# A change to a kernel

A Trainium2 kernel in raw Bass. Each change is traced through the code before it is run; then its result is given, and at the end why.

## The inputs

From the reference program:

~~~python
D_MODEL = 2048
BATCH = 1
SEQ = 256
DEPTH = 2
CHUNK = 64
HEAD_DIM = 64
ROPE_THETA = 10000.0
EPS = 1e-6
NEG_INF = -1e30
A_HEADS = 8
A_BACK = 8
REL_CLIP = 128
A_WIDTH = A_HEADS * HEAD_DIM
B_HEADS = 16
B_KV_HEADS = 2
B_GROUP = B_HEADS // B_KV_HEADS
WINDOW = 128
B_BACK = WINDOW // CHUNK - 1
B_WIDTH = B_HEADS * HEAD_DIM
B_KV_WIDTH = B_KV_HEADS * HEAD_DIM
C_HEADS = 4
C_DIM = HEAD_DIM
C_VDIM = 2 * HEAD_DIM
C_WIDTH = C_HEADS * C_VDIM
Q_BLOCK = 128
MIX_WIDTH = A_WIDTH + B_WIDTH + C_WIDTH
IN_COLS = [A_WIDTH, A_WIDTH, A_WIDTH, B_WIDTH, B_KV_WIDTH, B_KV_WIDTH, C_WIDTH, C_WIDTH, C_WIDTH]
IN_WIDTH = sum(IN_COLS)
D_FF = 4 * D_MODEL
kernel_name = "hybrid_chunk_streaming_encoder"
_drawn_inputs = setup_inputs
def setup_inputs(seed: int = 0) -> dict:
    key = jax.random.key(seed)
    ks = jax.random.split(key, 20)
    f32 = jnp.float32
    def nrm(k, shape, scale):
        return jax.random.normal(k, shape, f32) * scale
    def gain(k, shape):
        return 1.0 + 0.02 * jax.random.normal(k, shape, f32)
    L = DEPTH
    return {
        "x": jax.random.normal(ks[0], (BATCH, SEQ, D_MODEL), f32),
        "norm1_g": gain(ks[1], (L, D_MODEL)),
        "w_in": nrm(ks[2], (L, D_MODEL, IN_WIDTH), D_MODEL ** -0.5),
        "a_qnorm_g": gain(ks[3], (L, HEAD_DIM)),
        "a_knorm_g": gain(ks[4], (L, HEAD_DIM)),
        "a_rel_bias": nrm(ks[5], (L, A_HEADS, 2 * REL_CLIP + 1), 0.1),
        "b_qnorm_g": gain(ks[6], (L, HEAD_DIM)),
        "b_knorm_g": gain(ks[7], (L, HEAD_DIM)),
        "b_sinks": nrm(ks[8], (L, B_HEADS), 0.5),
        "c_qnorm_g": gain(ks[9], (L, C_DIM)),
        "c_knorm_g": gain(ks[10], (L, C_DIM)),
        "c_lambda_q1": nrm(ks[11], (L, C_DIM), 0.1),
        "c_lambda_k1": nrm(ks[12], (L, C_DIM), 0.1),
        "c_lambda_q2": nrm(ks[13], (L, C_DIM), 0.1),
        "c_lambda_k2": nrm(ks[14], (L, C_DIM), 0.1),
        "c_subln_g": gain(ks[15], (L, C_VDIM)),
        "w_out": nrm(ks[16], (L, MIX_WIDTH, D_MODEL), MIX_WIDTH ** -0.5),
        "norm2_g": gain(ks[17], (L, D_MODEL)),
        "w_up": nrm(ks[18], (L, D_MODEL, D_FF), D_MODEL ** -0.5),
        "w_down": nrm(ks[19], (L, D_FF, D_MODEL), D_FF ** -0.5),
    }
def setup_inputs(seed=0):
    import zlib
    import numpy as np
    out = dict(_drawn_inputs(seed))
    spreads = {}
    factors = {'norm1_g': 3.223,
     'a_qnorm_g': 8.0,
     'a_knorm_g': 8.0,
     'a_rel_bias': 6.883,
     'b_qnorm_g': 8.0,
     'b_knorm_g': 8.0,
     'b_sinks': 8.0,
     'c_qnorm_g': 5.85,
     'c_knorm_g': 5.398,
     'c_lambda_q1': 4.092,
     'c_lambda_q2': 3.028,
     'c_lambda_k2': 2.67,
     'c_subln_g': 6.217}
    for name, (base, spread) in spreads.items():
        noise = np.random.default_rng([zlib.crc32(name.encode()), seed]).standard_normal(out[name].shape)
        drawn = base * np.exp(spread * noise) if base else spread * noise
        out[name] = __import__('jax').numpy.asarray(drawn.astype(out[name].dtype))
    for name, factor in factors.items():
        out[name] = (out[name] * factor).astype(out[name].dtype)
    return out
~~~

## The kernel

This version passes the check below. Parts that the changes do not touch are left out, as marked.

~~~python
from contextlib import ExitStack
import concourse.bass as bass
import numpy as np
from concourse import mybir
F32 = mybir.dt.float32
F32R = mybir.dt.float32r
I32 = mybir.dt.int32
ALU = mybir.AluOpType
ACT = mybir.ActivationFunctionType
AX_X = mybir.AxisListType.X
P = 128
D = 2048
SEQ = 256
DEPTH = 2
CHUNK = 64
HD = 64
EPS = 1e-6
MASKED = -8e30
RT = SEQ // P
KT = D // P
IN_W = 4352
D_FF = 4 * D
CW = 512
REL = 128
RB = 2 * REL + 1
EXT = 384
PROJ = [("Cq", 2816, 512), ("Ck", 3328, 512), ("Cv", 3840, 512), ("Bkv", 2560, 256), ("Bq0", 1536, 512),
        ("Bq1", 2048, 512), ("Aq", 0, 512), ("Ak", 512, 512), ("Av", 1024, 512)]
NPROJ = len(PROJ)
UPC = 8
QK = [0, 1, 3, 4, 5, 6, 7]
ROPED = [0, 1, 3, 4, 5]
PU = NPROJ * UPC
PAIRS_CB, PAIRS_A = [6, 7, 2, 3, 4, 5], [0, 1]
OUT = ([(c, k) for c in (0, 1) for k in PAIRS_CB] + [(c, k) for k in PAIRS_A for c in (0, 1)]
       + [(c, k) for c in (2, 3) for k in PAIRS_CB + PAIRS_A])
OUT_LAST = {c: PU + max(i for i, u in enumerate(OUT) if u[0] == c) for c in range(4)}
UP0 = PU + len(OUT)
LOOP0 = UP0 + 32
LOOPS, LOOP_UNITS = 3, 64
DOWN3 = LOOP0 + LOOPS * LOOP_UNITS
UNITS = DOWN3 + 32
AHEAD = 4
RAWS = 8
FIRST_LOADS = 4
CHUNKS = NPROJ + 4 + 48
EVICTIONS = [(CHUNKS - 1) // 2, CHUNKS // 2]
LOOP_EVICTIONS = 6
SUMMED_UNITS = list(range(55, 83, 2))
VECTOR_SPLITS = UNITS - len(SUMMED_UNITS)
POOL_SCALES = {61: 6, 69: 7}
JOBS = 32
PAIRS = JOBS // 2
PAIR_AT = {**{25 + 4 * h: h for h in range(4)}, **{49 + 2 * n: 4 + n for n in range(8)}, **{71 + 2 * n: 12 + n for n in range(4)}}
EXPS = {s + 1: n for s, n in PAIR_AT.items()}
COMBINE = {s + 3: n for s, n in PAIR_AT.items() if n < 4}
WEIGHT = {s + 2: n for s, n in PAIR_AT.items() if n >= 4}
FILLS = 28
PROBS_T = {**{s + 5: n for s, n in PAIR_AT.items() if n < 4},
           **{s + 3 + m: 2 * n - 4 + m for s, n in PAIR_AT.items() if n >= 4 for m in range(2)}}
VALUES = {s + (7 if n < 4 else 5): n for s, n in PAIR_AT.items()}
MIXES = len(VALUES)
POST_C = {46: 0, 56: 1}
T_USE = {**{n + 3: ("x1", 5 + n) for n in range(3)}, 14: ("qk", 0, 0), 15: ("qk", 0, 1), 23: ("qk", 1, 0), 24: ("qk", 1, 1),
# ... lines 65 to 73 left out
T_STEPS = sorted(T_USE)
T_NUMBER = {s: n for n, s in enumerate(T_STEPS)}
T_USES = len(T_STEPS)
T_BEFORE = 6
PANEL_STEPS = [s for s in T_STEPS if T_USE[s][0] != "qk"]
PANEL_NUMBER = {s: n for n, s in enumerate(PANEL_STEPS)}
PANELS = len(PANEL_STEPS)
PANELS_BEFORE = 5
PANEL_OF_MIX = {T_USE[s][1]: n for n, s in enumerate(PANEL_STEPS) if T_USE[s][0] == "mixC"}
FIRST_X2 = min(n for n, s in enumerate(PANEL_STEPS) if T_USE[s][0] == "x2")
NORM_AT = {11: (0, 1), 13: (0, 0), 20: (1, 1), 22: (1, 0), 38: (3, 0), 45: (4, 0), 46: (4, 1), 52: (5, 0), 54: (5, 1),
           58: (6, 0), 60: (6, 1), 66: (7, 0), 68: (7, 1)}
NORMS = list(NORM_AT.values())
ROPES = [(0, 0), (1, 0), (3, 0), (3, 1), (4, 0), (4, 1), (5, 0), (5, 1)]
STATS_AT = {8 * c + 7 + 1: c for c in QK}
EARLY_PANELS = [s for s in PANEL_STEPS if s < UPC]
FIRST_HI = {**{s: [s + 3] for s in range(6)}, 6: [9, 10], 7: [11]}
FIRST_SPLITS = {**{s: [s + 2] for s in range(6)}, 6: [8, 9], 7: [10, 11]}
# ... lines 92 to 94 left out
R_G1, R_G2, R_AQ, R_AK, R_SUB, ROWS = 0, 32, 64, 66, 68, 70
C_ID, C_MASK, C_MASKB, C_COS, C_SIN, CONSTS = 0, 128, 384, 640, 704, 768
def seen(j):
    return P + (CHUNK if 8 <= j < 24 else 0)
CONST_COS = P
CONST_SIN, CONST_MASK, CONST_MASKB = CONST_COS + 64, CONST_COS + 128, CONST_COS + 132
ON_CHIP = CONST_MASKB + 4
BIG = 3.0e38
def lam_init(layer):
    return 0.8 - 0.6 * float(np.exp(-0.3 * layer))
def vector_splits(n):
    return n - sum(u < n for u in SUMMED_UNITS)
def before(n, parity):
    return (n - 1) // 2 if parity == 0 else n // 2
def encoder(nc, x_in, norm1_g, w_in, a_qnorm_g, a_knorm_g, a_rel_bias, b_qnorm_g, b_knorm_g, b_sinks, c_qnorm_g,
            c_knorm_g, c_lambda_q1, c_lambda_k1, c_lambda_q2, c_lambda_k2, c_subln_g, w_out, norm2_g, w_up, w_down,
            consts, out):
    with ExitStack() as ctx:
        def sb(name, shape, dt=F32):
            return ctx.enter_context(nc.sbuf_tensor(name, shape, dt))
        def sem(name):
            return ctx.enter_context(nc.semaphore(name))
        x = sb("x", [P, RT, D])
        xt_both = sb("xt", [P, KT, 2, SEQ], F32R)
        xt = [xt_both[:, :, h, :] for h in range(2)]
        ht = [sb(f"ht_{h}", [P, KT, SEQ], F32R) for h in ("hi", "lo")]
        raw_ring = sb("raw_ring", [P, RAWS, 2, CW])
        w_hi = sb("w_hi", [P, AHEAD, 2, CW], F32R)
        w_lo = sb("w_lo", [P, AHEAD, 2, CW], F32R)
# ... lines 124 to 132 left out
        rows = probs_t[0:ROWS, 0, 0:P]
# ... lines 134 to 152 left out
        rstd = sb("rstd", [P, 2, RT])
        psum = ctx.enter_context(nc.psum_tensor("psum", [P, 8, CW], F32))
        ps_t, acc = psum[:, 1, :], psum[:, 2:6, :]
        ps_s, ps_p, ps_v = [psum[:, 6, 0:3 * P], psum[:, 0, 0:3 * P]], psum[:, 7, :], ps_t
        ps_rows = psum[:, 0, :]
        ext_dram = nc.dram_tensor("ext_bias", (DEPTH, 8, EXT), F32, kind="Internal").ap()
        ident = const[:, 0:P]
        start_banks = [acc[:, n, :] for n in range(4)] + [ps_t[:, :]]
        def banks(n):
            return [acc[:, 2 * (n % 2) + r, :] for r in range(RT)] if n else [psum[:, 6, :], psum[:, 7, :]]
        def up_banks(n):
            return psum[:, 4 * (n % 2):4 * (n % 2) + 4, :]
        raw_loaded = [sem(f"raw_loaded{i}") for i in range(RAWS)]
        hi_ready = sem("hi_ready")
# ... lines 167 to 169 left out
        unit_done = sem("unit_done")
        evicted = [sem("evicted0"), sem("evicted1")]
# ... lines 172 to 189 left out
        panel_hi = sem("panel_hi")
        panel_done = sem("panel_done")
# ... lines 192 to 202 left out
        x_loaded = [sem(f"x_loaded{k}") for k in range(8)]
        ident_loaded, g1_loaded, const_loaded, rows_loaded, misc_loaded, rel_loaded, lam_loaded = (
            sem(f"{n}_loaded") for n in ("ident", "g1", "const", "rows", "misc", "rel", "lam"))
        cos_loaded, gains_loaded = sem("cos_loaded"), sem("gains_loaded")
        rows_t = sem("rows_t")
        lam_dot, lam_exp = sem("lam_dot"), sem("lam_exp")
        ext_ready, ext_stored = sem("ext_ready"), sem("ext_stored")
        cur_ready = sem("cur_ready")
        dve_chain, pool_chain = sem("dve_chain"), sem("pool_chain")
        zeroed = sem("zeroed")
        stored = sem("stored")
        row0_done, row0_out = sem("row0_done"), sem("row0_out")
        H_CHUNKS = 16
        class Place:
            def __init__(self, l, i=None):
                self.l, self.i = l, i
            def at(self, per_layer, n, per_turn=0):
                v = self.l * per_layer + n
                return v if self.i is None else v + self.i * per_turn
            def unit(self, u):
                return self.at(UNITS, u, LOOP_UNITS)
            def evictions(self, chunk):
                p = chunk % 2
                return self.at(EVICTIONS[p], before(chunk, p) + 1, LOOP_EVICTIONS)
        def lo_sum_of(pl, u):
            n = SUMMED_UNITS.index(u)
            return lo_summed[n % 2], 16 * pl.at(len(SUMMED_UNITS) // 2, n // 2 + 1)
        def mlp_steps(first, kinds):
            s, n = first, {UP0: 13, LOOP0: 17, DOWN3: 17 + 36}[first]
            for kind in kinds:
# ... lines 233 to 244 left out
        def layer_steps(eng, l, do_mix, do_mlp):
            pl = Place(l)
            for s in range(UP0):
                do_mix(pl, s)
            for st in mlp_steps(UP0, ["up"]):
                do_mlp(pl, *st)
            for i in range(LOOPS):
                for st in mlp_steps(LOOP0, ["down", "up"]):
                    do_mlp(Place(l, i), *st)
            for st in mlp_steps(DOWN3, ["down"]):
                do_mlp(pl, *st)
        def proj_or_out(s):
            if s < PU:
                return s // UPC, s % UPC, PROJ[s // UPC][2]
            c, k = OUT[s - PU]
            return NPROJ + c, k, CW
        def bcast(ap, shape):
            return ap.to_broadcast(shape)
        def late_chunk(s, part, c, k, lag):
            if part == "up":
                if k == lag and c > 0:
                    return c - 1, (c - 1) + (0 if s < LOOP0 else 4)
                return None
            if c == 0 and k == lag:
                return 3, 3 if s < DOWN3 else 3 + 4 * LOOPS
            return None
        def used(pl, s):
            return pl.l < DEPTH - 1 or s < DOWN3
        def load_x(eng, k):
            cols = slice(k * 2 * P, (k + 1) * 2 * P)
            eng.dma_start(x[:, :, cols], x_in[0, :, cols].rearrange("(r p) n -> p r n", p=P)).then_inc(x_loaded[k], 16)
        block = ctx.enter_context(nc.Block())
        @block.sync
        def _(sp):
            def load(pl, u, w, width, offset, cols):
                if u - RAWS in SUMMED_UNITS:
                    sp.wait_ge(*lo_sum_of(pl, u - RAWS))
                else:
                    sp.wait_ge(split_done, pl.at(VECTOR_SPLITS, vector_splits(u - RAWS + 1) + RAWS, LOOP_UNITS))
                sp.dma_start(raw_ring[:, u % RAWS, :, 0:cols],
                             bass.AP(w.tensor, offset, [[width, P], [P * width, 2], [1, cols]])).then_inc(raw_loaded[u % RAWS], 16)
            def load_proj(pl, u, layer):
                chunk, k, cols = proj_or_out(u % UNITS)
                load(pl, u, w_in, IN_W, layer * (D * IN_W) + (k * 2 * P * IN_W + PROJ[chunk][1]), cols)
            def mix(pl, s):
# ... lines 290 to 301 left out
                if s == 36:
# ... lines 303 to 307 left out
                    sp.dma_start(bias_t[CHUNK:P, :, :],
                                 bass.AP(ext_dram.tensor, at, [[1, CHUNK], [EXT, 8], [1, SEQ]])).then_inc(bias_loaded, 16)
            def load_up(pl, u, c, k):
                i = 0 if pl.i is None else pl.i
                col = (c + (0 if u < LOOP0 else 4)) * CW + i * (4 * CW)
                load(pl, u, w_up, D_FF, pl.l * (D * D_FF) + k * 2 * P * D_FF + col, CW)
            def load_down(pl, u, c, k, past=False):
                i = 0 if pl.i is None else pl.i
                row = (c // 4 + (2 * LOOPS if past else 0)) * (D_FF // 8) + k * 2 * P
                load(pl, u, w_down, D, pl.l * (D_FF * D) + i * (2 * (D_FF // 8) * D) + (row * D + (c % 4) * CW), CW)
# ... lines 318 to 327 left out
                else:
                    n = c * 4 + k + FIRST_LOADS
                    if n < 32:
                        load_down(pl, u, n // 4, n % 4, s >= DOWN3)
                    elif s < DOWN3:
                        load_up(pl, u, 0, n - 32)
                    elif pl.l < DEPTH - 1:
                        load_proj(pl, u, pl.l + 1)
            assert DEPTH == 2
            sp.dma_start(rows[R_G1:R_G1 + DEPTH * KT, :], norm1_g.rearrange("l (k p) -> (l k) p", p=P)).then_inc(g1_loaded, 16)
            for u in range(FIRST_LOADS):
                load_x(sp, u)
                load_proj(Place(0), u, 0)
            for l in range(DEPTH):
                layer_steps(sp, l, mix, mlp)
            for c in range(4):
                n = CHUNKS - 4 + c
                if c == 3:
                    sp.wait_ge(row0_out, 1)
                    sp.dma_start(out[0, 0:P, c * CW:(c + 1) * CW], x[:, 0, c * CW:(c + 1) * CW]).then_inc(stored, 16)
                    sp.wait_ge(evicted[n % 2], Place(DEPTH - 1).evictions(n) + 1)
                    sp.dma_start(out[0, P:SEQ, c * CW:(c + 1) * CW], x[:, 1, c * CW:(c + 1) * CW]).then_inc(stored, 16)
                    break
                sp.wait_ge(evicted[n % 2], Place(DEPTH - 1).evictions(n) + 1)
                sp.dma_start(out[0, :, c * CW:(c + 1) * CW].rearrange("(r p) n -> p r n", p=P),
                             x[:, :, c * CW:(c + 1) * CW]).then_inc(stored, 16)
            sp.wait_ge(stored, 16 * 5)
        @block.tensor
        def _(pe):
            def unit_is_split(pl, u):
                if u in SUMMED_UNITS:
                    pe.wait_ge(*lo_sum_of(pl, u))
                else:
                    pe.wait_ge(split_done, pl.at(VECTOR_SPLITS, vector_splits(u + 1) + RAWS, LOOP_UNITS))
            def rows_unit(pl, u, src, kts, chunk, first, last, cols):
                slot, p, bank = u % AHEAD, chunk % 2, banks(chunk)
                if first and chunk:
                    pe.wait_ge(evicted[p], pl.evictions(chunk))
                if first and not chunk:
                    pe.wait_ge(maxed, pl.at(JOBS, 1))
                    pe.wait_ge(pt_copied, pl.at(FILLS, 1))
                pe.wait_ge(hi_ready, pl.unit(u + 1))
                final = pl.l == DEPTH - 1 and u == UNITS - 1
                tiles = [(j, kt, r) for j, kt in enumerate(kts) for r in range(RT)]
                for group in [[t for t in tiles if t[2] == r] for r in range(RT)] if final else [tiles]:
                    for j, kt, r in group:
                        for n, t in enumerate(src):
                            pe.matmul(bank[r][:, 0:cols], t[:, kt, r * P:(r + 1) * P], w_hi[:, slot, j, 0:cols],
                                      start=first and j == 0 and n == 0, stop=False, skip_group_check=True)
                    unit_is_split(pl, u)
                    for j, kt, r in group:
                        mm = pe.matmul(bank[r][:, 0:cols], src[0][:, kt, r * P:(r + 1) * P], w_lo[:, slot, j, 0:cols],
                                       start=False, stop=last and j == 1, skip_group_check=True)
                    if final and r == 0:
                        mm.then_inc(row0_done, 1)
                mm.then_inc(unit_done, 1)
            def up_unit(pl, u, k, chunk):
                slot, p, bank = u % AHEAD, chunk % 2, up_banks(chunk)
                if k == 0:
                    pe.wait_ge(evicted[p], pl.evictions(chunk))
                pe.wait_ge(hi_ready, pl.unit(u + 1))
                tiles = [(2 * k + j, f, slot, j) for j in range(2) for f in range(4)]
                for kt, f, w, j in tiles:
                    both = xt_both[:, kt, :, :].rearrange("p h q -> p (h q)")
                    pe.matmul(bank[:, f, :], w_hi[:, w, j, f * P:(f + 1) * P], both, start=kt == 0, stop=False, skip_group_check=True)
                unit_is_split(pl, u)
                for kt, f, w, j in tiles:
                    mm = pe.matmul(bank[:, f, 0:SEQ], w_lo[:, w, j, f * P:(f + 1) * P], xt[0][:, kt, :], start=False,
                                   stop=kt == KT - 1, skip_group_check=True)
                mm.then_inc(unit_done, 1)
            def warm(n):
                for _ in range(n):
                    pe.transpose(ps_rows[:, 0:P], ident, ident)
            def transposes(blocks, bank=ps_t):
                for n, b in enumerate(blocks):
                    mm = pe.transpose(bank[:, n * P:(n + 1) * P], b, ident)
                mm.then_inc(t_ready, 1)
            def x_panel(k):
                return [x[:, r, kt * P:(kt + 1) * P] for kt in (2 * k, 2 * k + 1) for r in range(RT)]
# ... lines 407 to 446 left out
            def job_of(f):
                return 2 * f if f < 4 else f + 4
            def transpose_probs(pl, f):
                j = job_of(f)
                if f < 4:
                    pe.wait_ge(combined, pl.at(4, f + 1))
                else:
                    pe.wait_ge(weighted, pl.at(PAIRS - 4, (f - 4) // 2 + 1))
                pe.wait_ge(pt_copied, pl.at(FILLS, f + 1))
                for n in range(3):
                    mm = pe.transpose(ps_p[:, n * P:(n + 1) * P], probs[:, j % 4, n * P:(n + 1) * P], ident)
                mm.then_inc(pt_ready, 1)
            def values(pl, s, n):
                f = n if n < 4 else 2 * n - 4
                chunk = 2 if n < 4 else 3 if n < 12 else 8
                pe.wait_ge(evicted[chunk % 2], pl.evictions(chunk) + 1)
                pe.wait_ge(pt_copied, pl.at(FILLS, f + (2 if n < 4 else 3)))
                pe.wait_ge(pv_copied, pl.at(MIXES, n + 1))
                pe.wait_ge(t_free, pl.at(T_USES, T_BEFORE + sum(t < s for t in T_STEPS)))
                if n < 4:
                    v, t = [v_ca[:, t, n * P:(n + 1) * P] for t in range(RT)], probs_t[:, f % 3, :]
                    pe.matmul(ps_v[:, 0:P], t[:, 0:P], v[0], start=True, stop=True)
                    pe.matmul(ps_v[:, P:2 * P], t[:, P:2 * P], v[0], start=True, stop=False)
                    pe.matmul(ps_v[:, P:2 * P], t[:, 2 * P:3 * P], v[1], start=False, stop=True).then_inc(pv_ready, 1)
                    return
                heads = []
# ... lines 473 to 479 left out
                    cols = 2 * P if n >= 12 else P + CHUNK
                    pe.matmul(o[:, 0:cols], v[0], t[:, 0:cols], start=True, stop=False, skip_group_check=True)
                for o, v, t in heads:
                    mm = pe.matmul(o[:, P:2 * P], v[1], t[:, 2 * P:3 * P], start=False, stop=True, skip_group_check=True)
                mm.then_inc(pv_ready, 1)
            def mix(pl, s):
                chunk, k, cols = proj_or_out(s)
                if s < PU:
                    if chunk == 0:
                        pe.wait_ge(panel_done, pl.at(PANELS, k + 1))
                    rows_unit(pl, s, xt, (2 * k, 2 * k + 1), chunk, k == 0, k == UPC - 1, cols)
                else:
                    if k >= 6:
                        pe.wait_ge(panel_done, pl.at(PANELS, PANELS_BEFORE + PANEL_OF_MIX[k] + 1))
                    else:
                        pe.wait_ge(pv_copied, pl.at(MIXES, (2 * k + 1 if k >= 2 else 2 * k + 13) + 2))
                    rows_unit(pl, s, ht, (2 * k, 2 * k + 1), chunk, k == PAIRS_CB[0], k == PAIRS_A[1], cols)
                if pl.l == 0 and s < 3:
                    first_panel(2 + s)
                if pl.l == 0 and s == 18:
                    pe.wait_ge(rows_loaded, 16 * 4)
                    pe.transpose(ps_rows[:, 0:ROWS], rows, const[0:ROWS, 0:ROWS]).then_inc(rows_t, 1)
                if s in VALUES:
                    values(pl, s, VALUES[s])
# ... lines 504 to 509 left out
            def mlp(pl, s, part, buf, c, k, n):
                if part == "up":
                    if s < LOOP0 and c == 0:
                        pe.wait_ge(panel_done, pl.at(PANELS, PANELS_BEFORE + FIRST_X2 + k + 1))
                    if s == UP0:
                        pe.wait_ge(maxed, pl.at(JOBS, JOBS + 1))
# ... lines 516 to 520 left out
                else:
                    if k == 0 and c % 4 == 0:
                        done = (4 if s >= DOWN3 else 0) + 2 * (buf + 1) + (8 if s >= DOWN3 else 0)
                        pe.wait_ge(h_done, pl.at(H_CHUNKS, done, 4))
                    rows_unit(pl, s, ht, (8 * buf + 2 * k, 8 * buf + 2 * k + 1), n, k == 0, k == 3, CW)
                if s in T_USE and used(pl, s):
                    use_t(pl, s)
            pe.sem_inc(unit_done, AHEAD)
            pe.wait_ge(zeroed, 1)
            for _ in range(3):
                pe.matmul(ps_rows[:, 0:P], panel[:, 0, 0, 0:P], panel[:, 0, 0, 0:P], start=True, stop=True)
            pe.wait_ge(ident_loaded, 16)
            pe.wait_ge(g1_loaded, 16)
            n_g1 = DEPTH * KT
            pe.transpose(psum[:, 6, 0:n_g1], rows[0:n_g1, :], const[0:n_g1, 0:n_g1]).then_inc(t_ready, 1)
            def first_panel(k):
                pe.wait_ge(x_loaded[k], 16)
                transposes(x_panel(k), start_banks[k])
            warm(6)
            first_panel(0)
            warm(10)
            first_panel(1)
            warm(2)
            for l in range(DEPTH):
                layer_steps(pe, l, mix, mlp)
        @block.scalar
        def _(act):
            def split_hi(pl, u, cols=CW):
                act.wait_ge(raw_loaded[u % RAWS], pl.at(16 * UNITS // RAWS, 16 * (u // RAWS + 1), 16 * LOOP_UNITS // RAWS))
                act.wait_ge(unit_done, pl.unit(u + 1))
                act.copy(w_hi[:, u % AHEAD, :, 0:cols], raw_ring[:, u % RAWS, :, 0:cols]).then_inc(hi_ready, 1)
                if u in SUMMED_UNITS:
                    act.activation(w_lo[:, u % AHEAD, :, :], raw_ring[:, u % RAWS, :, :], ACT.Copy, scale=-1.0).then_inc(lo_negated, 1)
            def hi_of_panel(pl, s, n=None):
                if n is None:
                    n, use, wait = pl.at(PANELS, PANELS_BEFORE + PANEL_NUMBER[s]), T_USE[s], None
                    slot = PANEL_NUMBER[s] % 2
                    act.wait_ge(t_free, pl.at(T_USES, T_BEFORE + T_NUMBER[s] + 1))
                    k = use[1]
                    dst = xt[0] if use[0] in ("x1", "x2") else ht[0]
                else:
                    slot, k, dst = n % 2, n, xt[0]
                    act.wait_ge(t_free, n + 2)
                act.copy(dst[:, 2 * k:2 * k + 2, :], panel[:, slot, :, :]).then_inc(panel_hi, 1)
            def square_x(pl, which, c, count, waits):
                for s, v in waits:
                    act.wait_ge(s, v)
                for r in range(RT):
                    if count is not None or r:
                        act.wait_ge(x_squared, r if count is None else count + r)
                    act.activation(junk, x[:, r, c * CW:(c + 1) * CW], ACT.Square,
                                   accum_out=x_sums[:, which, r, c:c + 1]).then_inc(x_squared, 1)
# ... lines 573 to 604 left out
            def exponentials(pl, j):
                act.wait_ge(maxed, pl.at(JOBS, j + 2))
                s = probs[:, j % 4, :]
                act.activation(s[:, 0:P], s[:, 0:P], ACT.Exp, bias=neg_max[:, j, 0:1], scale=-1.0,
                               accum_out=sums[:, j, 0:1])
                lo = seen(j)
                last = act.activation(s[:, lo:3 * P], s[:, lo:3 * P], ACT.Exp, bias=neg_max[:, j, 1:2], scale=-1.0,
                                      accum_out=sums[:, j, 1:2])
                if 8 <= j < 24:
                    h = j - 8
                    last = act.activation(sink_e[:, h, :], neg_max[:, j, :], ACT.Exp, bias=cur[:, SINK + h:SINK + h + 1])
                last.then_inc(exped, 1)
            def copy_values(pl, n):
                act.wait_ge(pv_ready, pl.at(MIXES, n + 1))
                if n < 4:
                    act.copy(mixed[:, :, n * P:(n + 1) * P], ps_v[:, 0:2 * P].rearrange("p (r d) -> p r d", r=RT)).then_inc(pv_copied, 1)
                else:
                    act.copy(ht[0][:, n % 12, :], ps_v[:, 0:SEQ]).then_inc(pair_hi, 1)
# ... lines 623 to 658 left out
            def activations(pl, s, part, c, k, n):
                if part == "up" and k == UPC - 1:
                    act.wait_ge(unit_done, pl.unit(s + 1 + AHEAD))
                    act.copy(mlp_t[c % 2][:, :].rearrange("p (f q) -> p f q", f=4), up_banks(n)[:, :, SEQ:2 * SEQ]).then_inc(lo_out, 1)
                late = late_chunk(s, part, c, k, 1)
                if late is not None:
                    q, count = late
                    act.wait_ge(relu2, pl.at(H_CHUNKS, count + 1, 4))
                    act.copy(ht[0][:, 4 * q:4 * q + 4, :].rearrange("p k n -> p (k n)"), mlp_t[q % 2][:, :]).then_inc(h_hi, 1)
            def mlp(pl, s, part, buf, c, k, n):
                if s - 1 in PANEL_NUMBER and used(pl, s - 1):
# ... lines 670 to 677 left out
                    cc = EXPS_X1_LATE[s]
                    m = CHUNKS - 4 + cc
                    square_x(pl, 0, cc, pl.at(16, 16 + 2 * cc), [(evicted[m % 2], pl.evictions(m) + 1)])
            def tables():
                act.wait_ge(ext_ready, 1)
                act.dma_start(ext_dram.rearrange("l h n -> (l h) n"), rel_rows[:, 0:EXT]).then_inc(ext_stored, 16)
                act.wait_ge(lam_dot, 1)
                act.activation(lam[:, :], lam[:, :], ACT.Exp).then_inc(lam_exp, 1)
            act.dma_start(const[:, 0:P], consts[:, C_ID:C_ID + P]).then_inc(ident_loaded, 16)
            act.sem_inc(pv_copied, 1)
            start = Place(0)
            for n in range(2):
                hi_of_panel(start, None, n)
                split_hi(start, n)
            split_hi(start, 2)
            for l in range(DEPTH):
                layer_steps(act, l, mix, mlp)
        @block.vector
        def _(dve):
            links = [0]
            def link(ins):
                links[0] += 1
                ins.then_inc(dve_chain, 1)
                dve.wait_ge(dve_chain, links[0])
            def split_lo(pl, u, cols=CW):
                dve.wait_ge(hi_ready, pl.unit(u + 1))
                dve.tensor_tensor(w_lo[:, u % AHEAD, :, 0:cols], raw_ring[:, u % RAWS, :, 0:cols],
                                  w_hi[:, u % AHEAD, :, 0:cols].bitcast(F32), ALU.subtract).then_inc(split_done, 1)
            def panel_v(pl, s, n=None):
                if n is None:
                    use, slot, bank = T_USE[s], PANEL_NUMBER[s] % 2, ps_t[:, :]
                    dve.wait_ge(t_ready, pl.at(T_USES, T_BEFORE + T_NUMBER[s] + 1))
                    if s == PANEL_STEPS[0] and pl.l:
                        dve.wait_ge(cur_ready, pl.l + 1)
                    kind, k, g = use[0], use[1], par[:, 0, :] if pl.l == 0 and s in EARLY_PANELS else cur
                    col = {"x1": G1 if s < PU else G1_NEXT, "x2": G2}.get(kind)
                    if col is not None:
                        gain = g[:, col + 2 * k:col + 2 * k + 2]
                    else:
                        gain = bcast(g[:, SUBLN:SUBLN + 1], [P, 2])
                    dve.wait_ge(panel_done, pl.at(PANELS, PANELS_BEFORE + PANEL_NUMBER[s] - (s != PANEL_STEPS[0])))
                else:
                    slot = n % 2
                    dve.wait_ge(t_ready, n + 2)
                    bank = start_banks[n]
                    gain = par[:, 0, G1 + 2 * n:G1 + 2 * n + 2]
                    if n >= 2:
                        dve.wait_ge(panel_done, n - 1)
                dve.tensor_tensor(panel[:, slot, :, :], bank.rearrange("p (k q) -> p k q", k=2),
                                  gain.unsqueeze(2).to_broadcast([P, 2, SEQ]), ALU.mult).then_inc(t_free, 1)
            def panel_lo(pl, s, n=None):
                if n is None:
                    use, slot = T_USE[s], PANEL_NUMBER[s] % 2
                    dve.wait_ge(panel_hi, pl.at(PANELS, PANELS_BEFORE + PANEL_NUMBER[s] + 1))
                    hi, lo = xt if use[0] in ("x1", "x2") else ht
                    k = use[1]
                else:
                    slot, k, (hi, lo) = n % 2, n, xt
                    dve.wait_ge(panel_hi, n + 1)
                dve.tensor_tensor(lo[:, 2 * k:2 * k + 2, :], panel[:, slot, :, :], hi[:, 2 * k:2 * k + 2, :].bitcast(F32),
                                  ALU.subtract).then_inc(panel_done, 1)
            def row_norm(pl, which):
                dve.wait_ge(x_squared, pl.at(16, 8 if which == 0 else 16))
                tot = small[:, 4, 0:RT]
                total = dve.tensor_reduce(tot, x_sums[:, which, :, :], AX_X, ALU.add)
                if which == 0:
                    total.then_inc(row_total, 1)
                else:
                    link(total)
                    link(dve.tensor_scalar(tot, tot, 1.0 / D, EPS, ALU.mult, ALU.add))
                    dve.reciprocal(rstd[:, 1, :], tot).then_inc(rstd_ready, 1)
            def head_sums(pl, c):
                n = 4 if c == 3 else 16
                if c:
                    dve.wait_ge(evicted[c % 2], pl.evictions(c) + 1)
                else:
                    dve.wait_ge(first_out, pl.l + 1)
                dve.tensor_reduce(small[:, 5, 0:n], head_sq[:, 0:n * HD].rearrange("p (g d) -> p g d", d=HD), AX_X,
                                  ALU.add).then_inc(summed, 1)
# ... lines 757 to 760 left out
                def table(of, first, m):
                    return of[:, t, r, first:first + m].unsqueeze(1).to_broadcast([P, heads, m])
# ... lines 763 to 814 left out
            def copy_probs(pl, f):
                dve.wait_ge(pt_ready, pl.at(FILLS, f + 1))
                dve.tensor_copy(probs_t[:, f % 3, :], ps_p[:, 0:3 * P]).then_inc(pt_copied, 1)
# ... lines 818 to 844 left out
            def pair_lo(pl, n):
                dve.wait_ge(pair_hi, pl.at(PAIRS - 4, n - 3))
                dve.tensor_tensor(ht[1][:, n % 12, :], ps_v[:, 0:SEQ], ht[0][:, n % 12, :].bitcast(F32), ALU.subtract).then_inc(pv_copied, 1)
            def add_out(pl, s):
                c = [c for c in range(4) if OUT_LAST[c] == s][0]
                n, p = NPROJ + c, (NPROJ + c) % 2
                dve.wait_ge(unit_done, pl.unit(s + 1 + AHEAD))
                dve.wait_ge(evicted[p], pl.evictions(n))
                v = x[:, :, c * CW:(c + 1) * CW]
                dve.tensor_tensor(v, acc[:, 2 * p:2 * p + 2, :], v, ALU.add).then_inc(evicted[p], 1)
# ... lines 855 to 916 left out
            def mlp(pl, s, part, buf, c, k, n):
# ... lines 918 to 923 left out
                    row_norm(pl, 1)
                if part == "down" and k == 3:
                    p = n % 2
                    if c == 0:
                        dve.wait_ge(rstd_ready, pl.at(2, 2))
                    final = pl.l == DEPTH - 1 and s == UNITS - 1
                    if not final:
                        dve.wait_ge(unit_done, pl.unit(s + 1 + AHEAD))
                    dve.wait_ge(evicted[p], pl.evictions(n))
                    for r in range(RT):
                        v = x[:, r, (c % 4) * CW:(c % 4 + 1) * CW]
                        if final and r == 0:
                            dve.wait_ge(row0_done, 1)
                        if final and r == 1:
                            last.then_inc(row0_out, 1)
                            dve.wait_ge(unit_done, pl.unit(s + 1 + AHEAD))
                        last = dve.scalar_tensor_tensor(v, acc[:, 2 * p + r, :], rstd[:, 1, r:r + 1], v, ALU.mult, ALU.add)
                    last.then_inc(evicted[p], 1)
                if s == UNITS - 1 and more:
                    split_lo(pl, s + AHEAD)
                if part == "up" and k == UPC - 1:
                    v = mlp_t[c % 2][:, :].rearrange("p (f q) -> p f q", f=4)
                    dve.wait_ge(lo_out, pl.at(H_CHUNKS, (c + 1) + (0 if s < LOOP0 else 4), 4))
                    dve.tensor_tensor(v, up_banks(n)[:, :, 0:SEQ], v, ALU.add).then_inc(evicted[n % 2], 1)
                late = late_chunk(s, part, c, k, 0)
                if late is not None:
                    q, count = late
                    m = n - 1
                    dve.wait_ge(evicted[m % 2], pl.evictions(m) + 1)
                    dve.scalar_tensor_tensor(mlp_t[q % 2][:, :], mlp_t[q % 2][:, :], 0.0, mlp_t[q % 2][:, :], ALU.max,
                                             ALU.mult).then_inc(relu2, 1)
                late = late_chunk(s, part, c, k, 2)
                if late is not None:
# ... lines 957 to 963 left out
            def tables():
                dve.wait_ge(rel_loaded, 16)
                link(dve.tensor_scalar(rel_rows[:, 0:RB], rel_rows[:, 0:RB], 8.0, None, ALU.mult))
                dve.tensor_copy(rel_rows[:, RB:EXT], bcast(rel_rows[:, RB - 1:RB], [DEPTH * 8, EXT - RB])).then_inc(ext_ready, 1)
                dve.wait_ge(lam_loaded, 16 * 4)
                for l in range(DEPTH):
                    for m in range(2):
                        a, b = (lam_in[:, n * P + l * HD:n * P + (l + 1) * HD] for n in (2 * m, 2 * m + 1))
                        last = dve.tensor_tensor_reduce(mixed[:, 1, (2 * l + m) * HD:(2 * l + m + 1) * HD], a, b, 1.0, 0.0,
                                                        ALU.mult, ALU.add, lam[:, 2 * l + m:2 * l + m + 1])
                last.then_inc(lam_dot, 1)
            def parameters():
                dve.wait_ge(rows_t, 1)
                def both(first, n):
                    return ps_rows[:, first:first + DEPTH * n].rearrange("p (l k) -> p l k", l=DEPTH)
                dve.tensor_copy(par[:, :, G2:G2 + KT], both(R_G2, KT))
# ... lines 980 to 992 left out
            dve.sem_inc(split_done, RAWS)
            dve.memset(panel[:, 0, 0, 0:P], 0.0).then_inc(zeroed, 1)
            dve.memset(bias_t[0:CHUNK, :, 0:CHUNK], MASKED)
            dve.memset(par[:, :, ONE:ONE + 1], 1.0)
            dve.wait_ge(t_ready, 1)
            dve.tensor_copy(par[:, :, G1:G1 + KT], psum[:, 6, 0:DEPTH * KT].rearrange("p (l k) -> p l k", l=DEPTH)).then_inc(t_free, 1)
            dve.wait_ge(t_free, 1)
            start = Place(0)
            panel_v(start, None, 0)
            panel_lo(start, None, 0)
            dve.sem_inc(maxed, 1)
            dve.sem_inc(pt_copied, 1)
            panel_v(start, None, 1)
            split_lo(start, 0)
            panel_lo(start, None, 1)
            split_lo(start, 1)
            for l in range(DEPTH):
                layer_steps(dve, l, mix, mlp)
        @block.gpsimd
        def _(pool):
            links = [0]
            def link(ins):
                links[0] += 1
                ins.then_inc(pool_chain, 1)
                pool.wait_ge(pool_chain, links[0])
            def load_rotation():
                pool.dma_start(const[:, CONST_COS:CONST_MASK], consts[:, C_COS:CONSTS]).then_inc(cos_loaded, 16)
                for n, g in enumerate((c_qnorm_g, c_knorm_g, b_knorm_g, b_qnorm_g)):
                    pool.dma_start(gains[:, :, n, :], bass.AP(g.tensor, 0, [[0, P], [HD, DEPTH], [1, HD]])).then_inc(gains_loaded, 16)
            def load_small():
                pool.dma_start(rel_rows[:, 0:RB], a_rel_bias.rearrange("l h n -> (l h) n")).then_inc(rel_loaded, 16)
                for n, g in enumerate((c_lambda_q1, c_lambda_k1, c_lambda_q2, c_lambda_k2)):
                    pool.dma_start(lam_in[:, n * P:(n + 1) * P], bass.AP(g.tensor, 0, [[0, P], [1, P]])).then_inc(lam_loaded, 16)
                for g, row in ((a_qnorm_g, R_AQ), (a_knorm_g, R_AK)):
                    pool.dma_start(rows[row:row + DEPTH, :].rearrange("l (t d) -> l t d", t=2),
                                   bass.AP(g.tensor, 0, [[HD, DEPTH], [0, 2], [1, HD]])).then_inc(rows_loaded, 16)
                pool.dma_start(rows[R_SUB:R_SUB + DEPTH, :], c_subln_g).then_inc(rows_loaded, 16)
                pool.dma_start(rows[R_G2:R_G2 + DEPTH * KT, :], norm2_g.rearrange("l (k p) -> (l k) p", p=P)).then_inc(rows_loaded, 16)
                pool.dma_start(par[:, :, SINK:SINK + 16],
                               bass.AP(b_sinks.tensor, 0, [[0, P], [16, DEPTH], [1, 16]])).then_inc(misc_loaded, 16)
            def rope_tables(l):
                half = HD // 2
                cos, sin = (const[:, k:k + RT * half].rearrange("p (r d) -> p r d", r=RT) for k in (CONST_COS, CONST_SIN))
                for t in range(4):
                    for lo in (0, half):
                        own = gains[:, l, t, lo:lo + half].unsqueeze(1).to_broadcast([P, RT, half])
                        other = gains[:, l, t, half - lo:HD - lo].unsqueeze(1).to_broadcast([P, RT, half])
                        pool.tensor_tensor(rope_c[:, t, :, lo:lo + half], cos, own, ALU.mult)
                        last = pool.tensor_tensor(rope_s[:, t, :, lo:lo + half], sin, other, ALU.mult)
                link(last)
                pool.sem_inc(rope_ready, 1)
            def rsqrt(dst, sq, n, scale, row=0):
                v = small[:, row, 0:n]
                link(pool.tensor_scalar(v, sq, scale, EPS, ALU.mult, ALU.add))
                return pool.tensor_tensor(dst, v, minus_half[:, 0:n], ALU.pow)
            def head_scale(l, c):
                n = 4 if c == 3 else 16
                pool.wait_ge(summed, Place(l).at(len(QK), QK.index(c) + 1))
                rsqrt(small[:, 8, 0:n], small[:, 5, 0:n], n, 1.0 / HD).then_inc(head_rstd, 1)
# ... lines 1052 to 1060 left out
                def table(rope, r, lo, m):
                    return rope[:, t, r, lo:lo + m].unsqueeze(1).to_broadcast([P, heads, m])
# ... lines 1063 to 1096 left out
_INS = ["x", "norm1_g", "w_in", "a_qnorm_g", "a_knorm_g", "a_rel_bias", "b_qnorm_g", "b_knorm_g", "b_sinks", "c_qnorm_g",
# ... lines 1098 to 1113 left out
def kernel(**inputs):
# ... lines 1115 to 1118 left out
    for name in _INS + ["consts"]:
        a = np.ascontiguousarray(_constants() if name == "consts" else inputs[name])
        arrays[f"in_{name}_dram"] = a
        args.append(nc.dram_tensor(f"in_{name}_dram", a.shape, mybir.dt.from_np(a.dtype), kind="ExternalInput").ap())
    args.append(nc.dram_tensor("out_0_dram", (1, SEQ, D), F32, kind="ExternalOutput").ap())
# ... lines 1124 to 1127 left out
~~~

## The check

Each version is built for the chip and then run in the instruction-level simulator with its race detector on. The run must end, and the outputs must be finite and agree with the reference within bounds. A version can fail by a data race, a semaphore race, a deadlock, NaN or inf, wrong values, a read of memory that it has not written, or a refusal by the build. The simulator fills memory that was never written with NaN and refuses most reads of bytes that still belong to an earlier tile. The race detector takes semaphore waits and drains, with what follows from them, as order. Queue order serves between TensorE's matmuls and transposes, except in the row-tile case below; on another engine it does not order a compute instruction's write after an earlier compute instruction's read, whatever the distance. It also counts as data races, when nothing orders them, two engines on one PSUM bank and 32-partition quadrant, reads included; two matmuls from different row tiles of one tiling mode into one bank and quadrant; and two Pool instructions in which different Q7 cores both read or both write the same 16 partitions, the cores being counted from each operand's start partition. A wait on an engine's compute instruction covers its earlier compute instructions. Most reads of SBUF or PSUM bytes last written under another tensor's name are refused, padding included.

## Change 1, to the kernel above

~~~diff
--- before.py
+++ after.py
@@ -209,7 +209,7 @@
         ext_ready, ext_stored = sem("ext_ready"), sem("ext_stored")
         cur_ready = sem("cur_ready")
         dve_chain, pool_chain = sem("dve_chain"), sem("pool_chain")
-        zeroed = sem("zeroed")
+        zeroed, half_ready, half_done, half_out = sem("zeroed"), sem("half_ready"), sem("half_done"), sem("half_out")
         stored = sem("stored")
         row0_done, row0_out = sem("row0_done"), sem("row0_out")
         H_CHUNKS = 16
@@ -334,7 +334,6 @@
                     elif pl.l < DEPTH - 1:
                         load_proj(pl, u, pl.l + 1)
             assert DEPTH == 2
-            sp.dma_start(rows[R_G1:R_G1 + DEPTH * KT, :], norm1_g.rearrange("l (k p) -> (l k) p", p=P)).then_inc(g1_loaded, 16)
             for u in range(FIRST_LOADS):
                 load_x(sp, u)
                 load_proj(Place(0), u, 0)
@@ -345,13 +344,15 @@
                 if c == 3:
                     sp.wait_ge(row0_out, 1)
                     sp.dma_start(out[0, 0:P, c * CW:(c + 1) * CW], x[:, 0, c * CW:(c + 1) * CW]).then_inc(stored, 16)
+                    sp.wait_ge(half_out, 1)
+                    sp.dma_start(out[0, P:SEQ, D - CW:D - CW // 2], x[:, 1, D - CW:D - CW // 2]).then_inc(stored, 16)
                     sp.wait_ge(evicted[n % 2], Place(DEPTH - 1).evictions(n) + 1)
-                    sp.dma_start(out[0, P:SEQ, c * CW:(c + 1) * CW], x[:, 1, c * CW:(c + 1) * CW]).then_inc(stored, 16)
+                    sp.dma_start(out[0, P:SEQ, D - CW // 2:D], x[:, 1, D - CW // 2:D]).then_inc(stored, 16)
                     break
                 sp.wait_ge(evicted[n % 2], Place(DEPTH - 1).evictions(n) + 1)
                 sp.dma_start(out[0, :, c * CW:(c + 1) * CW].rearrange("(r p) n -> p r n", p=P),
                              x[:, :, c * CW:(c + 1) * CW]).then_inc(stored, 16)
-            sp.wait_ge(stored, 16 * 5)
+            sp.wait_ge(stored, 16 * 6)
         @block.tensor
         def _(pe):
             def unit_is_split(pl, u):
@@ -359,6 +360,34 @@
                     pe.wait_ge(*lo_sum_of(pl, u))
                 else:
                     pe.wait_ge(split_done, pl.at(VECTOR_SPLITS, vector_splits(u + 1) + RAWS, LOOP_UNITS))
+            def first_unit(bank, kts):
+                def rows(n, t, w, start):
+                    for r in range(RT):
+                        mm = pe.matmul(bank[r][:, :], xt[t][:, kts[n], r * P:(r + 1) * P], w[:, 0, n, :], start=start, stop=False,
+                                       skip_group_check=True)
+                    return mm
+                rows(0, 0, w_hi, True)
+                pe.wait_ge(hi_ready, 1)
+                rows(1, 0, w_hi, False)
+                pe.wait_ge(panel_done, 1)
+                rows(0, 1, w_hi, False)
+                rows(1, 1, w_hi, False)
+                unit_is_split(Place(0), 0)
+                rows(0, 0, w_lo, False)
+                rows(1, 0, w_lo, False).then_inc(unit_done, 1)
+            def last_unit(pl, u, src, bank, kts):
+                slot = u % AHEAD
+                for r, first, cols, done in ((0, 0, CW, row0_done), (1, 0, CW // 2, half_done), (1, CW // 2, CW // 2, unit_done)):
+                    c = slice(first, first + cols)
+                    for j, kt in enumerate(kts):
+                        for t in src:
+                            pe.matmul(bank[r][:, c], t[:, kt, r * P:(r + 1) * P], w_hi[:, slot, j, c], start=False, stop=False,
+                                      skip_group_check=True)
+                    unit_is_split(pl, u)
+                    for j, kt in enumerate(kts):
+                        mm = pe.matmul(bank[r][:, c], src[0][:, kt, r * P:(r + 1) * P], w_lo[:, slot, j, c], start=False, stop=j == 1,
+                                       skip_group_check=True)
+                    mm.then_inc(done, 1)
             def rows_unit(pl, u, src, kts, chunk, first, last, cols):
                 slot, p, bank = u % AHEAD, chunk % 2, banks(chunk)
                 if first and chunk:
@@ -366,20 +395,24 @@
                 if first and not chunk:
                     pe.wait_ge(maxed, pl.at(JOBS, 1))
                     pe.wait_ge(pt_copied, pl.at(FILLS, 1))
+                if pl.l == 0 and u == 0:
+                    pe.wait_ge(half_ready, 1)
+                    pe.wait_ge(panel_hi, 1)
+                    first_unit(bank, kts)
+                    return
                 pe.wait_ge(hi_ready, pl.unit(u + 1))
-                final = pl.l == DEPTH - 1 and u == UNITS - 1
+                if pl.l == DEPTH - 1 and u == UNITS - 1:
+                    last_unit(pl, u, src, bank, kts)
+                    return
                 tiles = [(j, kt, r) for j, kt in enumerate(kts) for r in range(RT)]
-                for group in [[t for t in tiles if t[2] == r] for r in range(RT)] if final else [tiles]:
-                    for j, kt, r in group:
-                        for n, t in enumerate(src):
-                            pe.matmul(bank[r][:, 0:cols], t[:, kt, r * P:(r + 1) * P], w_hi[:, slot, j, 0:cols],
-                                      start=first and j == 0 and n == 0, stop=False, skip_group_check=True)
-                    unit_is_split(pl, u)
-                    for j, kt, r in group:
-                        mm = pe.matmul(bank[r][:, 0:cols], src[0][:, kt, r * P:(r + 1) * P], w_lo[:, slot, j, 0:cols],
-                                       start=False, stop=last and j == 1, skip_group_check=True)
-                    if final and r == 0:
-                        mm.then_inc(row0_done, 1)
+                for j, kt, r in tiles:
+                    for n, t in enumerate(src):
+                        pe.matmul(bank[r][:, 0:cols], t[:, kt, r * P:(r + 1) * P], w_hi[:, slot, j, 0:cols],
+                                  start=first and j == 0 and n == 0, stop=False, skip_group_check=True)
+                unit_is_split(pl, u)
+                for j, kt, r in tiles:
+                    mm = pe.matmul(bank[r][:, 0:cols], src[0][:, kt, r * P:(r + 1) * P], w_lo[:, slot, j, 0:cols],
+                                   start=False, stop=last and j == 1, skip_group_check=True)
                 mm.then_inc(unit_done, 1)
             def up_unit(pl, u, k, chunk):
                 slot, p, bank = u % AHEAD, chunk % 2, up_banks(chunk)
@@ -486,7 +519,8 @@
                 chunk, k, cols = proj_or_out(s)
                 if s < PU:
                     if chunk == 0:
-                        pe.wait_ge(panel_done, pl.at(PANELS, k + 1))
+                        if pl.l or k:
+                            pe.wait_ge(panel_done, pl.at(PANELS, k + 1))
                     rows_unit(pl, s, xt, (2 * k, 2 * k + 1), chunk, k == 0, k == UPC - 1, cols)
                 else:
                     if k >= 6:
@@ -536,9 +570,9 @@
             def first_panel(k):
                 pe.wait_ge(x_loaded[k], 16)
                 transposes(x_panel(k), start_banks[k])
-            warm(6)
+            warm(4)
             first_panel(0)
-            warm(10)
+            warm(8)
             first_panel(1)
             warm(2)
             for l in range(DEPTH):
@@ -684,11 +718,15 @@
                 act.wait_ge(lam_dot, 1)
                 act.activation(lam[:, :], lam[:, :], ACT.Exp).then_inc(lam_exp, 1)
             act.dma_start(const[:, 0:P], consts[:, C_ID:C_ID + P]).then_inc(ident_loaded, 16)
+            act.dma_start(rows[R_G1:R_G1 + DEPTH * KT, :], norm1_g.rearrange("l (k p) -> (l k) p", p=P)).then_inc(g1_loaded, 16)
             act.sem_inc(pv_copied, 1)
             start = Place(0)
-            for n in range(2):
-                hi_of_panel(start, None, n)
-                split_hi(start, n)
+            act.wait_ge(raw_loaded[0], 16)
+            act.copy(w_hi[:, 0, 0, :], raw_ring[:, 0, 0, :]).then_inc(half_ready, 1)
+            hi_of_panel(start, None, 0)
+            act.copy(w_hi[:, 0, 1, :], raw_ring[:, 0, 1, :]).then_inc(hi_ready, 1)
+            hi_of_panel(start, None, 1)
+            split_hi(start, 1)
             split_hi(start, 2)
             for l in range(DEPTH):
                 layer_steps(act, l, mix, mlp)
@@ -930,13 +968,16 @@
                     if not final:
                         dve.wait_ge(unit_done, pl.unit(s + 1 + AHEAD))
                     dve.wait_ge(evicted[p], pl.evictions(n))
+                    if final:
+                        for r, first, cols, done, out_of in ((0, 0, CW, (row0_done, 1), row0_out), (1, 0, CW // 2, (half_done, 1), half_out),
+                                                             (1, CW // 2, CW // 2, (unit_done, pl.unit(s + 1 + AHEAD)), evicted[p])):
+                            dve.wait_ge(*done)
+                            v = x[:, r, 3 * CW + first:3 * CW + first + cols]
+                            dve.scalar_tensor_tensor(v, acc[:, 2 * p + r, first:first + cols], rstd[:, 1, r:r + 1], v, ALU.mult,
+                                                     ALU.add).then_inc(out_of, 1)
+                        return
                     for r in range(RT):
                         v = x[:, r, (c % 4) * CW:(c % 4 + 1) * CW]
-                        if final and r == 0:
-                            dve.wait_ge(row0_done, 1)
-                        if final and r == 1:
-                            last.then_inc(row0_out, 1)
-                            dve.wait_ge(unit_done, pl.unit(s + 1 + AHEAD))
                         last = dve.scalar_tensor_tensor(v, acc[:, 2 * p + r, :], rstd[:, 1, r:r + 1], v, ALU.mult, ALU.add)
                     last.then_inc(evicted[p], 1)
                 if s == UNITS - 1 and more:
@@ -999,9 +1040,10 @@
             dve.wait_ge(t_free, 1)
             start = Place(0)
             panel_v(start, None, 0)
-            panel_lo(start, None, 0)
             dve.sem_inc(maxed, 1)
             dve.sem_inc(pt_copied, 1)
+            dve.wait_ge(half_ready, 1)
+            panel_lo(start, None, 0)
             panel_v(start, None, 1)
             split_lo(start, 0)
             panel_lo(start, None, 1)
~~~

### Trace

**1. The hunks in order.**
- New semaphores `half_ready`, `half_done`, `half_out`.
- SP: the `norm1_g` load into `rows` leaves this queue. The last store (row tile 1, columns 1536 to 2047) becomes two stores of 256 columns, and the closing wait becomes 96.
- PE: new `first_unit` (w_hi/w_lo slot 0, `xt`, banks 6 and 7) and new `last_unit` (three groups into acc banks, with `row0_done`, `half_done`, `unit_done`). `rows_unit` branches to them.
- PE `mix`: the `panel_done` wait is skipped for layer 0, k = 0. The `warm` counts fall.
- ACT: gains the `norm1_g` load. The copy of unit 0 into `w_hi` is cut in two.
- DVE `mlp`: the final eviction is in three parts, followed by a return.
- DVE start: the `maxed` and `pt_copied` increments move ahead of `panel_lo` 0, and a `half_ready` wait is added.

**2. The moved gain load.** Does anything read `rows[0:32]` early? PE still waits `g1_loaded` 16 before the transpose into `psum[:, 6, 0:n_g1]`. The Pool loads write rows 32 and up. An ACT-issued plain DMA is HWDGE and legal. ACT issues it before its first wait, so nothing blocks it. Closed.

**3. ACT start.** `act.wait_ge(raw_loaded[0], 16)` matches the single load of u = 0. The first copy writes `w_hi[:, 0, 0, :]` and sets `half_ready` to 1. `hi_of_panel` 0 waits `t_free` 2: one increment from the par copy, one from `panel_v` 0. Then `w_hi[:, 0, 1, :]` sets `hi_ready` to 1. The old `unit_done` >= 1 wait is gone, but slot 0 has no earlier user. `split_hi` 1 waits `unit_done` 2 against the initial 4. `hi_ready` still reaches 1, 2, 3 for units 0, 1, 2, so the counts hold.

**4. DVE start.** `panel_v` 0 needs `t_ready` 2, from PE's gain transpose and `first_panel(0)`. Then `maxed` and `pt_copied` go up. Could the earlier `maxed` let PE write bank 6 under the DVE gain copy? The copy carries `t_free`, and `dve.wait_ge(t_free, 1)` precedes the increment, so that copy has completed. `half_ready` depends on the SP load and ACT, and of DVE only on its opening `split_done` increment, which comes before this wait; there is no cycle. `panel_lo` 0 waits `panel_hi` 1, which follows ACT's wait on `t_free` 2, so its read of `panel` slot 0 is ordered after `panel_v` 0. `split_lo` 0 waits `hi_ready` 1, which also covers ACT's earlier half copy. The reload of raw slot 0 at u = 8 waits for that split, and so also covers both ACT reads.

**5. `first_unit`.** With kts = (0, 1), PE has waited `half_ready` 1 and `panel_hi` 1.
- `rows(0, 0, w_hi, True)`: xt hi tile 0 times w_hi half 0, start set, one matmul in each of banks 6 and 7.
- `hi_ready` 1, then `rows(1, 0, w_hi, False)`: xt hi tile 1 is in the same panel copy.
- `panel_done` 1, then both lo products. `split_done` follows, then both w_lo products.

That is six products per row tile, as in the old loop: (hi + lo) times w_hi, plus hi times w_lo, for two tiles. Only the first in each bank has start. Width is 512, equal to PROJ[0]. `unit_done` goes to 5 as before. The skipped `panel_done` wait reappears inside before lo is read. `first_panel(2)` comes afterwards, into a fresh acc bank. No fault here.

**6. `warm`.** It writes only bank 0 from PE; fewer repetitions change no count.

**7. Final stores.** SP issues three full chunk stores, then row tile 0, then columns 1536 to 1791, then 1792 to 2047. Six stores make 96. `half_out` gets one DVE increment, and `evicted[p]` one from the third part. The three column ranges cover 512 in each row tile. Each store waits for the part that writes its bytes.

**8. `last_unit` products.** The last down unit has k = 3, so start was false in the old code too. Row tile 0 does 512 columns. Row tile 1 does columns 0 to 255, then 256 to 511, with w_hi and w_lo slices matching. The sums are complete. `unit_done` is incremented once, by the third group, whose completion covers the earlier ones because matmuls complete in program order.

**9. Which banks are busy when DVE reads?** The chunk is not 0, so `banks(n)` gives `acc[:, 2 * (n % 2) + r, :]`. An acc bank is 512 fp32, exactly 2 KiB. Row tile 0 uses bank 2 + 2p and row tile 1 uses bank 3 + 2p.
- Part 1: DVE waits `row0_done` and reads bank 2 + 2p. PE is now on bank 3 + 2p. Different banks, so this is safe.
- Part 2: DVE waits `half_done` and reads `acc[:, 2 * p + 1, 0:256]`, bank 3 + 2p, all four quadrants.
- Meanwhile PE's third group writes `bank[1][:, 256:512]`, the same bank 3 + 2p, all 128 partitions.

Does anything hold PE back? From the end of group 2 to the end of group 3 the only PE wait is `unit_is_split(pl, u)`, inside group 3, for a split that was already met in group 1 and does not depend on DVE's read. PE never waits `half_out`; only SP does. Does DVE wait for group 3? Its `unit_done` wait stands after the second `scalar_tensor_tensor`. So group 3's four w_hi and two w_lo matmuls are unordered with the DVE read of the first half.

**10. Do disjoint columns save it?** The Trainium skill's PSUM page says the unit of collision is bank × 32-partition quadrant, and that a TensorE write against a VectorE read collides even at disjoint columns of one bank. The check counts that as a data race. The old code split only by row tile, which was also a split by bank; the new cut at column 256 is inside a bank.

**11. The early return.** It skips `split_lo` under `more`, which concerns a following unit, and late-chunk work, which needs c = 0 while here c = 7. Part of `mlp` is left out and is not judged. Any effect would come after the conflict.

**12. Weighing.** The start-up rework closes on its waits, with correct counts and values. The one fault is at the end of layer 1: a DVE read of columns 0 to 255 and PE writes of columns 256 to 511 in one PSUM bank, with no wait in either direction. It stands in every schedule, because no semaphore chain joins the two. No hang or earlier bad value appears before it. The forecast is a report of a PSUM bank conflict as a data race.

Verdict before the run: it fails with a data race (chance of passing: 4 in 100).

### Result

The version failed with a data race.

~~~text
PsumBankConflict: PSUM bank conflict (core 0): DVE READ(psum) and the earlier PE WRITE(psum) both use PSUM bank 3, partitions 0-31, and nothing orders them: the earlier instruction is PE instruction #10353 and engine DVE is only synchronized with PE instructions through #10347.
Prior Instruction I-14049 :  PE Matmult out=[dt.float32@psum_set+1792:[[4096, 128], [1, 256]]] in=[dt.float32r@w_lo_set+3840:[[4096, 128], [1, 256]], dt.float32r@ht_hi_set+3968:[[4096, 128], [1, 128]]] start_tensor_calc=False stop_tensor_calc=True tile_size=(128, 128) tile_position=(0, 0)  update:S[unit_done]++1
Current Instruction I-19869 : DVE TensorScalarPtr wait:S[half_done]>=1 out=[dt.float32@x_set+3584:[[4096, 128], [1, 256]]] in=[dt.float32@psum_set+1536:[[4096, 128], [1, 256]], dt.float32@rstd_set+3:[[4, 128], [1, 1]], dt.float32@x_set+3584:[[4096, 128], [1, 256]]] op0=AluOpType.mult reverse0=False op1=AluOpType.add reverse1=False apply_transpose=False is_tensor_scalar_addr=False is_scalar_tensor_tensor=True is_tensor_tensor_scan=False negate_second_output=False  update:S[half_out]++1
~~~

## Trying a fix

Steps 9 and 10 found it: DVE instruction I-19869, released by `half_done`, reads bank 3 at `psum_set+1536`, while PE's I-14049 (#10353), in group three, writes bank 3 at `psum_set+1792`; DVE knows PE only through #10347. The repair gives that column half its own bank throughout chunk 60.

~~~diff
--- before.py
+++ after.py
@@ -163,4 +163,5 @@
         def up_banks(n):
             return psum[:, 4 * (n % 2):4 * (n % 2) + 4, :]
+        last_parts = [(0, 0, CW, banks(CHUNKS - 1)[0]), (1, 0, CW // 2, banks(CHUNKS - 1)[1]), (1, CW // 2, CW // 2, psum[:, 7, :])]
         raw_loaded = [sem(f"raw_loaded{i}") for i in range(RAWS)]
         hi_ready = sem("hi_ready")
@@ -378,13 +379,13 @@
             def last_unit(pl, u, src, bank, kts):
                 slot = u % AHEAD
-                for r, first, cols, done in ((0, 0, CW, row0_done), (1, 0, CW // 2, half_done), (1, CW // 2, CW // 2, unit_done)):
+                for (r, first, cols, part), done in zip(last_parts, (row0_done, half_done, unit_done)):
                     c = slice(first, first + cols)
                     for j, kt in enumerate(kts):
                         for t in src:
-                            pe.matmul(bank[r][:, c], t[:, kt, r * P:(r + 1) * P], w_hi[:, slot, j, c], start=False, stop=False,
+                            pe.matmul(part[:, c], t[:, kt, r * P:(r + 1) * P], w_hi[:, slot, j, c], start=False, stop=False,
                                       skip_group_check=True)
                     unit_is_split(pl, u)
                     for j, kt in enumerate(kts):
-                        mm = pe.matmul(bank[r][:, c], src[0][:, kt, r * P:(r + 1) * P], w_lo[:, slot, j, c], start=False, stop=j == 1,
+                        mm = pe.matmul(part[:, c], src[0][:, kt, r * P:(r + 1) * P], w_lo[:, slot, j, c], start=False, stop=j == 1,
                                        skip_group_check=True)
                     mm.then_inc(done, 1)
@@ -405,12 +406,14 @@
                     last_unit(pl, u, src, bank, kts)
                     return
-                tiles = [(j, kt, r) for j, kt in enumerate(kts) for r in range(RT)]
-                for j, kt, r in tiles:
+                in_last = pl.l == DEPTH - 1 and u >= UNITS - 4
+                parts = last_parts if in_last else [(r, 0, cols, bank[r]) for r in range(RT)]
+                tiles = [(j, kt, r, slice(at, at + m), b) for j, kt in enumerate(kts) for r, at, m, b in parts]
+                for j, kt, r, c, b in tiles:
                     for n, t in enumerate(src):
-                        pe.matmul(bank[r][:, 0:cols], t[:, kt, r * P:(r + 1) * P], w_hi[:, slot, j, 0:cols],
+                        pe.matmul(b[:, c], t[:, kt, r * P:(r + 1) * P], w_hi[:, slot, j, c],
                                   start=first and j == 0 and n == 0, stop=False, skip_group_check=True)
                 unit_is_split(pl, u)
-                for j, kt, r in tiles:
-                    mm = pe.matmul(bank[r][:, 0:cols], src[0][:, kt, r * P:(r + 1) * P], w_lo[:, slot, j, 0:cols],
+                for j, kt, r, c, b in tiles:
+                    mm = pe.matmul(b[:, c], src[0][:, kt, r * P:(r + 1) * P], w_lo[:, slot, j, c],
                                    start=False, stop=last and j == 1, skip_group_check=True)
                 mm.then_inc(unit_done, 1)
@@ -970,9 +973,9 @@
                     dve.wait_ge(evicted[p], pl.evictions(n))
                     if final:
-                        for r, first, cols, done, out_of in ((0, 0, CW, (row0_done, 1), row0_out), (1, 0, CW // 2, (half_done, 1), half_out),
-                                                             (1, CW // 2, CW // 2, (unit_done, pl.unit(s + 1 + AHEAD)), evicted[p])):
+                        for (r, first, cols, part), done, out_of in zip(last_parts, ((row0_done, 1), (half_done, 1), (unit_done, pl.unit(s + 1 + AHEAD))),
+                                                                        (row0_out, half_out, evicted[p])):
                             dve.wait_ge(*done)
                             v = x[:, r, 3 * CW + first:3 * CW + first + cols]
-                            dve.scalar_tensor_tensor(v, acc[:, 2 * p + r, first:first + cols], rstd[:, 1, r:r + 1], v, ALU.mult,
+                            dve.scalar_tensor_tensor(v, part[:, first:first + cols], rstd[:, 1, r:r + 1], v, ALU.mult,
                                                      ALU.add).then_inc(out_of, 1)
                         return
~~~

DVE reads banks 2, 3 and 7 in turn, each after its last matmul. The four units of chunk 60 all accumulate the last half in bank 7, each part having its own start. Bank 7's earlier user among printed lines, up chunk 51, was read out before chunk 53 began, through `evicted[1]`. Semaphore counts stay as they were. The remaining risk is a left-out use of bank 7 or a second fault in the start-up rework. Chance of passing: 88 in 100.

The patched version passed the check.

The run confirms that three banks for the three parts close the conflict, with outputs within bounds; it was not run on a chip. The patch cures the fault and adds no wait, so the last group of matmuls may still overlap the DVE's second read. It gives up bank 7 during chunk 60, and it cuts row tile 1's matmuls in two in the chunk's first three units as well; change 1 cut only those of the last unit. No other printed place shows the slip.

## Why change 1 failed

The deciding rule stands in the check's text and in the Trainium skill's PSUM page: two engines conflict by bank and 32-partition quadrant, even at disjoint columns.

Before the change the last unit was cut only by row tile, and `banks(n)` gives each row tile its own bank. The DVE read of row tile 1 waited for `unit_done`.

A chip would be exposed too (not run). The skill reports status 1004 for such a TensorE write and VectorE read in flight together, and mostly wrong data for the colliding reader.

The trace in hindsight. The forecast was right. Step 9 decided it: nothing holds PE between groups two and three, and the DVE's `unit_done` wait comes only after the second read. Step 10 supplied the bank and quadrant rule. The start-up rework of steps 2 to 6 stays in the patched version, so its order and counts are settled for the check, not for a chip. The early return that step 11 weighs stays too, and the patched version passes with it.

To carry over. When a final matmul is split so that another engine can drain the first part early, check that the cut falls between PSUM banks or quadrants; distinct columns of one bank in the same quadrant need a wait: either PE waits for the read before its next matmul there, or the reader waits for PE's last matmul there.
